# A change to a kernel

A Trainium2 kernel in raw Bass. Each change is traced through the code before it is run; then its result is given, and at the end why.

## The inputs

From the reference program:

~~~python
D_MODEL = 1024
BATCH = 1
SEQ = 1024
DEPTH = 1
DEC_BATCH = 8
DEC_SEQ = 1
PAST_LEN = 2048
PAGE_SIZE = 128
NSA_HEADS = 8
NSA_KV_HEADS = 2
NSA_GROUP = NSA_HEADS // NSA_KV_HEADS
HEAD_DIM = 64
ROPE_DIM = HEAD_DIM // 4
ROPE_THETA = 500000.0
CMP_BLOCK = 32
CMP_STRIDE = 16
SEL_BLOCK = 64
SEL_TOPN = 16
WINDOW = 512
Q_BLOCK = 128
FORCE_BONUS = 1000.0
N_NSA_ROWS = 4
DN_HEADS = 4
DN_HEAD_DIM = 128
DN_WIDTH = DN_HEADS * DN_HEAD_DIM
DN_CONV = 4
DN_CHUNK = 64
N_GROUPS = 4
EXPERTS_PER_GROUP = 8
N_EXPERTS = N_GROUPS * EXPERTS_PER_GROUP
TOP_K = 2
D_EXPERT = 512
MOE_BLOCK = 128
EPS = 1e-6
NSA_Q_COLS = NSA_HEADS * HEAD_DIM
NSA_KV_COLS = NSA_KV_HEADS * HEAD_DIM
SPLIT_SIZES = (NSA_Q_COLS,) + (NSA_KV_COLS,) * 6 + (NSA_HEADS * 3, 3 * DN_WIDTH, DN_HEADS, DN_HEADS, DN_WIDTH, D_MODEL, D_MODEL)
IN_COLS = sum(SPLIT_SIZES)
kernel_name = 'hybrid_nsa_gdn_hmoe_step'
~~~

The reference program's inputs, by name, type and shape:

~~~text
x_prompt: float32 [1, 1024, 1024]
x_sample: float32 [8, 1, 1024]
cache_nsa: float32 [1, 160, 128, 4, 2, 64]
page_table: int32 [8, 16]
state_win: float32 [1, 8, 512, 2, 2, 64]
state_dn_conv: float32 [1, 8, 3, 1536]
state_dn_S: float32 [1, 8, 4, 128, 128]
norm_mix: float32 [1, 1024]
w_in: float32 [1, 1024, 5408]
q_norm: float32 [1, 64]
k_norm: float32 [1, 3, 64]
cmp_pos: float32 [1, 2, 32, 64]
w_cmp: float32 [1, 2, 32, 64, 64]
dn_conv_w: float32 [1, 4, 1536]
dn_A_log: float32 [1, 4]
dn_dt_bias: float32 [1, 4]
dn_norm: float32 [1, 128]
w_proj_a: float32 [1, 512, 1024]
w_proj_b: float32 [1, 512, 1024]
w_out: float32 [1, 1024, 1024]
norm_ffn: float32 [1, 1024]
w_router_g: float32 [1, 1024, 4]
b_router_g: float32 [1, 4]
w_router_e: float32 [1, 1024, 32]
b_router_e: float32 [1, 32]
w_gate: float32 [1, 32, 1024, 512]
w_up: float32 [1, 32, 1024, 512]
w_down: float32 [1, 32, 512, 1024]
~~~

## The kernel

This version passes the check below. Parts that the changes do not touch are left out, as marked.

~~~python
from contextlib import ExitStack
import numpy as np
import concourse.bass as bass
from concourse import mybir
F32 = mybir.dt.float32
I32 = mybir.dt.int32
ALU = mybir.AluOpType
ACT = mybir.ActivationFunctionType
AX = mybir.AxisListType
P = 128
D = 1024
KD = D // P
# ... lines 13 to 15 left out
NT = TP // P
# ... lines 17 to 28 left out
NCP = 63
# ... lines 30 to 33 left out
Q0, KC0, VC0, KS0, VS0, KW0, VW0, NG0 = 0, 512, 640, 768, 896, 1024, 1152, 1280
# ... lines 35 to 37 left out
    cols, where, at = [], {}, 0
    def put(name, a):
        nonlocal at
        full = np.zeros((P, int(np.prod(a.shape[1:]))), np.float32)
        full[:a.shape[0]] = a.reshape(a.shape[0], -1)
        cols.append(full)
        where[name] = (at, full.shape[1])
        at += full.shape[1]
# ... lines 46 to 81 left out
    return np.concatenate(cols, axis=1).astype(np.float32), where
# ... lines 83 to 88 left out
    def at(self, name, offset, shape, dt=F32):
        self.n += 1
        return self.nc.alloc_sbuf_tensor_at(f"{name}_{self.n}", shape, dt, offset=offset)
# ... lines 92 to 105 left out
        self.L, self.start, self.end = L, start, end
# ... lines 107 to 120 left out
A_FREE = A_OA + DH * TT * 4
# ... lines 122 to 127 left out
A_SMALL = A_END - 4096
# ... lines 129 to 131 left out
        sem = L.signals.named("")
        x_loaded = [sem(f"n_x_loaded{i}") for i in range(3)]
        gain_loaded, squares_done, rs_ready, xn_ready, tp_done, ht_done, dve_step = map(
            sem, ("n_gain_loaded", "n_squares_done", "n_rs_ready", "n_xn_ready", "n_tp_done", "n_ht_done", "n_dve_step"))
# ... lines 136 to 141 left out
        rows = [P] * NT + [TS]
        block = ctx.enter_context(nc.Block())
        @block.sync
        def _(sp):
            sp.dma_start(g[:, :], gain.rearrange("(k p) -> p k", p=P), allow_slow_non_contiguous=True).then_inc(gain_loaded, 16)
            for t, n in enumerate(rows):
                if t >= 3:
                    sp.wait_ge(xn_ready, t - 2)
                src = x_p[0, t * P:(t + 1) * P, :] if t < NT else x_s[:, 0, :]
                sp.dma_start(x[0:n, t % 3, :], src).then_inc(x_loaded[t % 3], 16)
        @block.scalar
        def _(act):
            for t, n in enumerate(rows):
                act.wait_ge(x_loaded[t % 3], 16 * (t // 3 + 1))
                if t >= 1:
                    act.wait_ge(squares_done, t)
                nc.scalar.activation(junk[0:n, :], x[0:n, t % 3, :], ACT.Square, accum_out=ss[0:n, t:t + 1]).then_inc(squares_done, 1)
        @block.gpsimd
        def _(pool):
            for t, n in enumerate(rows):
                pool.wait_ge(squares_done, t + 1)
                pool.tensor_scalar(ss[0:n, t:t + 1], ss[0:n, t:t + 1], 1.0 / D, EPS, ALU.mult, ALU.add).then_inc(dve_step, 1)
                pool.wait_ge(dve_step, t + 1)
                pool.tensor_tensor(rs[0:n, t:t + 1], ss[0:n, t:t + 1], C["mhalf"][0:n, 0:1], ALU.pow).then_inc(rs_ready, 1)
# ... lines 166 to 197 left out
        sem = L.signals.named("")
# ... lines 199 to 205 left out
        units = []
        for c, (pieces, at) in enumerate(loads):
# ... lines 208 to 220 left out
        counts, done = [], [0, 0]
        for c, (pieces, _) in enumerate(loads):
# ... lines 223 to 227 left out
        block = ctx.enter_context(nc.Block())
# ... lines 229 to 254 left out
        def _(act):
            for i, (c, rows, n, m, t, dst) in enumerate(units):
                if i % 2 == 0:
                    act.wait_ge(mm_done, i + 1)
                    nc.scalar.copy(dst, source(i, c, rows, n)).then_inc(act_copied, 1)
        @block.vector
        def _(dve):
            for i, (c, rows, n, m, t, dst) in enumerate(units):
                if i % 2 == 1:
                    dve.wait_ge(mm_done, i + 1)
                    nc.vector.tensor_copy(dst, source(i, c, rows, n)).then_inc(dve_copied, 1)
class Steps:
    def __init__(self, engine, semaphore):
        self.engine, self.semaphore, self.n = engine, semaphore, 0
    def __call__(self, ins):
        self.n += 1
        ins.then_inc(self.semaphore, 1)
        self.engine.wait_ge(self.semaphore, self.n)
def block_conv(nc, L, PS, C, state_conv, conv_w, dnT, convT, out_conv_p, out_conv_s):
    NC = 12
    NR = 4 + 3 * TS
    ctx = ExitStack()
    with ctx:
        sem = L.signals.named("")
        rows_loaded, rows_tp, rows_copied, tail_tp, tail_copied, stored, conv_done, silu_done, sq_done, sum_done, sum_copied, root_done, diag_done, bcast_done, unit_done, dve_step = map(
            sem, ("c_rows_loaded", "c_rows_tp", "c_rows_copied", "c_tail_tp", "c_tail_copied", "c_stored", "c_conv_done",
                  "c_silu_done", "c_sq_done", "c_sum_done", "c_sum_copied", "c_root_done", "c_diag_done", "c_bcast_done", "c_unit_done", "c_dve_step"))
        rows = L.at("conv_rows", A_OB, [NR, NC * P])
# ... lines 283 to 288 left out
        units = [(c, j, t0, n) for c in range(8) for j, (t0, n) in enumerate(((0, 512), (512, 512), (TP, TS)))]
        block = ctx.enter_context(nc.Block())
# ... lines 291 to 303 left out
                ins = nc.tensor.transpose(PS[0][:, c * NR:(c + 1) * NR], rows[0:NR, c * P:(c + 1) * P], C["ident"][0:NR, 0:NR])
            ins.then_inc(rows_tp, 1)
            for c in range(NC):
                ins = nc.tensor.transpose(PS[1 + c // 4][0:3 + TS, (c % 4) * P:(c % 4 + 1) * P], dnT[:, c, TP - 3:TT], C["ident"][:, :])
# ... lines 308 to 372 left out
                    ins = nc.gpsimd.tensor_tensor(diag[:, u % 2], C["ident"].unsqueeze(1).to_broadcast([P, 4, P]),
                                                  rn[:, 32 * j + c:32 * j + 32:8].unsqueeze(2).to_broadcast([P, 4, P]), ALU.mult)
                else:
                    ins = nc.gpsimd.tensor_tensor(diag[0:TS, u % 2, 0, 0:TS], C["ident"][0:TS, 0:TS],
                                                  rn[0:TS, 64 + c:65 + c].to_broadcast([TS, TS]), ALU.mult)
                ins.then_inc(diag_done, 1)
        @block.scalar
        def _(act):
            act.wait_ge(tail_tp, 1)
            for c in range(NC):
                act.wait_ge(conv_done, c + 1)
                nc.scalar.activation(dnT[:, c, :], acc[:, c % 2, :], ACT.Silu).then_inc(silu_done, 1)
# ... lines 385 to 387 left out
        sem = L.signals.named("")
        loaded, dve_step, act_step = map(sem, ("d_loaded", "d_dve_step", "d_act_step"))
# ... lines 390 to 392 left out
        block = ctx.enter_context(nc.Block())
        cases = ((P, NT, R[:, :, RAB:RAB + 4], R[:, :, RAB + 4:RZ], ab_p), (TS, 1, Rs[:, RAB:RAB + 4].unsqueeze(1), Rs[:, RAB + 4:RZ].unsqueeze(1), ab_s))
        @block.sync
        def _(sp):
            sp.dma_start(par[:, 0:4], A_log.unsqueeze(0).to_broadcast([P, 4])).then_inc(loaded, 16)
            sp.dma_start(par[:, 4:8], dt_bias.unsqueeze(0).to_broadcast([P, 4])).then_inc(loaded, 16)
# ... lines 399 to 426 left out
        sem = L.signals.named("g_")
        gates_done, rows_tp, grow_done, kk_done, qk_done = map(sem, ("gates", "rows_tp", "grow", "kk", "qk"))
        w_done, w_copied, z_done, tu_done, mask_done, first_mask, t_init = map(sem, ("w", "w_copied", "z", "tu", "mask", "first_mask", "t_init"))
        first_tp, wT_done, wT_copied, vnew_done, vnew_copied, o_done, qs_scaled, s_done, s_ready = map(
            sem, ("first_tp", "wT", "wT_copied", "vnew", "vnew_copied", "o", "qs_scaled", "s", "s_ready"))
        d_in, d_exp, a_ready, qkd_ready, kv_ready, o_ready, dve_step, col_done, s_stored, small_ready = map(
            sem, ("d_in", "d_exp", "a_ready", "qkd_ready", "kv_ready", "o_ready", "dve_step", "col", "s_stored", "small"))
        t, u = Region(L, A_OA, A_END - 512), Region(L, A_OB, A_R)
        H4 = [P, DH, P]
        tg, D1, D2, Tm, Wb, wT, vnew, S, o, Bf = (t(n, H4) for n in ("tg", "D1", "D2", "T", "W", "wT", "vnew", "S", "o", "B_first"))
# ... lines 437 to 447 left out
        block = ctx.enter_context(nc.Block())
        bc = lambda m: m.unsqueeze(1).to_broadcast(H4)
        col = lambda m: m.unsqueeze(2).to_broadcast(H4)
# ... lines 451 to 464 left out
                    nc.tensor.transpose(PS[0][:, hs[h]], dnT[:, 4 + h, tok(c)], C["ident"])
                for h in heads:
                    ins = nc.tensor.transpose(PS[1][:, hs[h]], dnT[:, 8 + h, tok(c)], C["ident"])
# ... lines 468 to 481 left out
                    ins = nc.tensor.transpose(PS[3][:, hs[h]], Bf[:, h, :], C["ident"])
# ... lines 483 to 559 left out
                nc.gpsimd.tensor_tensor(Tm[:, :, :], bc(C["ident"]), Bf[:, :, :], ALU.subtract).then_inc(t_init, 1)
# ... lines 561 to 602 left out
                nc.vector.scalar_tensor_tensor(Um[i][:, :, :], v4(PS[3]), -1.0, bc(C["ident"]), ALU.mult, ALU.add).then_inc(tu_done, 1)
# ... lines 604 to 680 left out
        def _(sp):
            sp.wait_ge(s_ready, NT + 1)
            sp.dma_start(S_out.rearrange("h d e -> d h e"), S[:, :, :]).then_inc(s_stored, 16)
            sp.wait_ge(s_stored, 16)
def block_delta_sample(nc, L, PS, C, state_S, dnT, ab_s, Os, S_out):
    ctx = ExitStack()
    with ctx:
        sem = L.signals.named("e_")
        S_loaded = sem("S_loaded")
        S_stored = [sem("S_stored0"), sem("S_stored1")]
        diag_done, row_done, row_ready, kS_done, v_ready, vdiag_done, vb_done, T1_done, S_ready, o_done, o_copied, otp_done, dve_step = map(
# ... lines 692 to 705 left out
        block = ctx.enter_context(nc.Block())
# ... lines 707 to 718 left out
                nc.gpsimd.tensor_tensor(rdiag[:, i], C["ident"][0:TS, 0:TS].unsqueeze(1).to_broadcast([TS, DH, TS]),
                                        ab_s[0:TS, 0, 4 * i:4 * i + 4].unsqueeze(2).to_broadcast([TS, DH, TS]), ALU.mult).then_inc(diag_done, 1)
# ... lines 721 to 724 left out
                nc.gpsimd.tensor_tensor(diag[:, b % 2], C["ident"].unsqueeze(1).to_broadcast([P, DH, P]),
                                        vn[:, :, b].unsqueeze(2).to_broadcast([P, DH, P]), ALU.mult).then_inc(vdiag_done, 1)
# ... lines 727 to 750 left out
                ins = nc.tensor.transpose(PS[4][0:TS, h * P:(h + 1) * P], oT[:, h, :], C["ident"])
            ins.then_inc(otp_done, 1)
        @block.scalar
        def _(act):
            act.wait_ge(row_done, 1)
            nc.scalar.activation(row[:, 0], PS[3][:, 0:32].rearrange("p (h b) -> p h b", h=DH), ACT.Exp).then_inc(row_ready, 1)
            nc.scalar.copy(row[:, 1], PS[3][:, 32:64].rearrange("p (h b) -> p h b", h=DH)).then_inc(row_ready, 1)
# ... lines 758 to 781 left out
def block_delta_gate(nc, L, PS, C, dnT, Os, R, Rs, dn_norm, obT):
    ctx = ExitStack()
    with ctx:
        sem = L.signals.named("h_")
        loaded, silu_done, zg_done, sq_done, ss_done, mean_done, r_done, y_done, tp_done, copied, dve_step = map(
# ... lines 787 to 793 left out
        tiles = [(c, P, dnT[:, 8:12, c * P:(c + 1) * P], R[:, c, RZ:RW].rearrange("p (h n) -> p h n", h=DH)) for c in range(NT)]
        tiles.append((NT, TS, Os[:, :].rearrange("p (h n) -> p h n", h=DH), Rs[:, RZ:RW].rearrange("p (h n) -> p h n", h=DH)))
        block = ctx.enter_context(nc.Block())
        @block.sync
        def _(sp):
            sp.dma_start(gain[:, :], dn_norm.unsqueeze(0).to_broadcast([P, P])).then_inc(loaded, 16)
        @block.scalar
        def _(act):
            for c, n, o, z in tiles:
                nc.scalar.activation(z, z, ACT.Silu).then_inc(silu_done, 1)
            for c, n, o, z in tiles:
                act.wait_ge(tp_done, c + 1)
                nc.scalar.copy(obT[:, :, c * P:c * P + n], PS[c % 2][:, :].rearrange("p (h n) -> p h n", h=DH)[:, :, 0:n]).then_inc(copied, 1)
# ... lines 807 to 842 left out
                    ins = nc.tensor.transpose(PS[c % 2][:, h * P:h * P + n], y[0:n, c % 2, h, :], C["ident"][0:n, 0:n])
                ins.then_inc(tp_done, 1)
GROUPS = ((Q0, 8, 0), (KS0, 2, 8), (KW0, 2, 10))
def block_qk(nc, L, PS, C, q_norm, k_norm, state_win, R, Rs, gates_p, gates_s, qT, kT, kv_p, kv_s, win_p, win_s):
    ctx = ExitStack()
    with ctx:
        sem = L.signals.named("q_")
        loaded, sq_done, ss_done, mean_done, r_done, gain_ready, x_done, xg_done, rope_done, tp_done, act_copied, dve_copied, stored, passed, dve_step = map(
            sem, ("loaded", "sq", "ss", "mean", "r", "gain", "x", "xg", "rope", "tp", "act_copied", "dve_copied", "stored", "passed", "dve_step"))
        T = Region(L, A_MID, A_OA)
# ... lines 853 to 855 left out
        T = Region(L, A_FREE, A_SMALL)
# ... lines 857 to 860 left out
        block = ctx.enter_context(nc.Block())
# ... lines 862 to 934 left out
                    ins = nc.tensor.transpose(PS[2 * (c % 2)][:, j * P:j * P + n], pair, C["ident"][0:n, 0:n])
# ... lines 936 to 939 left out
                    ins = nc.tensor.transpose(PS[2 * (c % 2) + 1][:, j * P:j * P + n], x[:, at:at + P], C["ident"][0:n, 0:n])
                ins.then_inc(tp_done, 1)
        @block.scalar
        def _(act):
            nc.scalar.activation(gates_p[:, :, :], R[:, :, NG0:RAB], ACT.Sigmoid)
            nc.scalar.activation(gates_s[:, :], Rs[:, NG0:RAB], ACT.Sigmoid)
            for c, n, x in cases:
                act.wait_ge(tp_done, 2 * c + 1)
                nc.scalar.copy(qT[:, :, c * P:c * P + n], PS[2 * (c % 2)][:, :].rearrange("p (j n) -> p j n", j=4)[:, :, 0:n]).then_inc(act_copied, 1)
# ... lines 949 to 954 left out
def block_compress_prompt(nc, L, PS, C, cmp_pos, w_cmp, kT, cpos, kv_cmp):
    ctx = ExitStack()
    with ctx:
# ... lines 958 to 961 left out
        W = L.at("m_w", A_OA, [P, 2, 8, 2, 64])
        T = Region(L, A_FREE, A_SMALL)
        pos = T("m_pos", [32, P])
        posT = T("m_posT", [P, 32])
        X = T("m_X", [P, 2, 2, 64])
# ... lines 967 to 969 left out
        def _(sp):
            sp.dma_start(pos[:, :], cmp_pos.rearrange("i (q t) d -> (i q) (t d)", t=2)).then_inc(pos_loaded, 16)
            for i in range(2):
                for g in range(2):
                    for a in range(2):
                        sp.dma_start(Wg[64 * g:64 * g + 64, i, :, a, :], w_cmp[i, 16 * a:16 * a + 16].rearrange("l d e -> d l e")).then_inc(w_loaded, 16)
        @block.scalar
        def _(act):
            load_pair_weights(nc, act, w_cmp, W, pair_loaded)
            act.wait_ge(half_done, 1)
            v = PS[8].rearrange("p (b n) -> p b n", b=8)[:, 2:4, 0:128].rearrange("p g (i n) -> p g i n", i=2)
            nc.scalar.copy(X[64:P, :, :, 0:NCP], v[64:P, :, :, 1:NCP + 1]).then_inc(x_copied, 1)
        @block.tensor
        def _(pe):
            pe.wait_ge(pos_loaded, 16)
            nc.tensor.transpose(PS[0][:, 0:32], pos[:, :], C["ident"][0:32, 0:32]).then_inc(pos_tp, 1)
            pe.wait_ge(w_loaded, 128)
            for i in range(2):
                for l in range(16):
                    for g in range(2):
                        rows = slice(64 * g, 64 * g + 64)
                        ins = nc.tensor.matmul(PS[2 + g][:, 64 * i:64 * i + 64], Wg[rows, i, l, :, :].rearrange("p a e -> p (a e)"),
                                               kT[rows, 2 + i, l:l + 16 * NCP + 1:16], start=(l == 0), stop=(l == 15))
# ... lines 993 to 1002 left out
            for i in range(2):
                for g in range(2):
                    ins = nc.tensor.matmul(PS[4][0:NCP, P * i + 64 * g:P * i + 64 * g + 64], X[:, g, i, 0:NCP], twin[:, :], start=True, stop=True)
            ins.then_inc(kv_done, 1)
        @block.vector
        def _(dve):
            nc.vector.tensor_tensor(twin[:, :], C["ident"][:, 0:64], C["ident"][:, 64:P], ALU.add).then_inc(twin_ready, 1)
# ... lines 1010 to 1013 left out
            nc.vector.tensor_copy(X[0:64, :, :, 0:NCP], v[0:64, :, :, 0:NCP]).then_inc(x_copied, 1)
# ... lines 1015 to 1020 left out
            for i in range(2):
                nc.vector.tensor_tensor(kv_cmp[0:NCP, i, :], PS[4][0:NCP, P * i:P * i + P], cpos[0:NCP, i, :], ALU.add)
def block_cmp_norm(nc, L, PS, C, k_gain, n, B, kc, kcT, base, end, bank=0):
    ctx = ExitStack()
    with ctx:
        sem = L.signals.named(f"r{B}_")
        loaded, mean_done, r_done, k_ready, tp_done, copied, dve_step = map(sem, ("loaded", "mean", "r", "k_ready", "tp", "copied", "dve_step"))
        T = Region(L, base, end)
        gain = T("r_gain", [P, HD])
        sq = T("r_sq", [P, 2 * B, HD])
        mean, r = T("r_mean", [P, 2 * B]), T("r_r", [P, 2 * B])
        rot = [T(f"r_rot{i}", [P, 2 * B, ROT]) for i in range(4)]
# ... lines 1033 to 1035 left out
        def _(sp):
            sp.dma_start(gain[:, :], k_gain.unsqueeze(0).to_broadcast([P, HD])).then_inc(loaded, 16)
        @block.gpsimd
        def _(pool):
            pool.wait_ge(mean_done, 1)
            nc.gpsimd.tensor_tensor(r[0:n, :], mean[0:n, :], C["mhalf"][0:n, 0:1].to_broadcast([n, 2 * B]), ALU.pow).then_inc(r_done, 1)
        @block.vector
        def _(dve):
            step = Steps(dve, dve_step)
            step(nc.vector.tensor_tensor(sq[0:n], x, x, ALU.mult))
            step(nc.vector.tensor_reduce(mean[0:n, :], sq[0:n], AX.X, ALU.add))
# ... lines 1047 to 1056 left out
            nc.vector.tensor_tensor(rc, b, cos, ALU.mult)
            step(nc.vector.tensor_tensor(rd, a, sin, ALU.mult))
            nc.vector.tensor_tensor(a, ra, rb, ALU.subtract)
            nc.vector.tensor_tensor(b, rc, rd, ALU.add).then_inc(k_ready, 1)
            for s in range(B):
                dve.wait_ge(tp_done, s + 1)
                nc.vector.tensor_copy(kcT[:, s, 0:n], PS[bank + s % 2][:, 0:n]).then_inc(copied, 1)
        @block.tensor
        def _(pe):
            pe.wait_ge(k_ready, 1)
            for s in range(B):
                if s >= 2:
                    pe.wait_ge(copied, s - 1)
                nc.tensor.transpose(PS[bank + s % 2][:, 0:n], kc[:, s, :], C["ident"][0:n, 0:n]).then_inc(tp_done, 1)
def block_attend_prompt(nc, L, PS, C, qT, kT, kcT, kv_cmp, R, gates, oaT):
    NWT = WIN // P
    SEL, WINB, CMP, PW = 0, TP, TP + (NWT + 1) * P, TP + (NWT + 1) * P + 64
# ... lines 1074 to 1231 stand in the diff
        sem = L.signals.named("w_")
        zeroed, qbd_ready, loaded, other_loaded, tp_done, act_copied, dve_copied, s_done, new_done = map(
            sem, ("zeroed", "qbd", "loaded", "other_loaded", "tp", "act_copied", "dve_copied", "s", "new"))
        kw = L.at("w_k", A_R, [P, TS, WIN // P, P])
        kwT = L.at("w_kT", A_R + 16384, [P, TS, WIN])
        block = ctx.enter_context(nc.Block())
        @block.sync
        def _(sp):
            for b in range(TS):
                sp.dma_start(kw[:, b], state_win[b, :, 0:P].rearrange("(t p) c -> p t c", p=P)).then_inc(loaded, 16)
            sp.dma_start(pages[:, :], page_table.rearrange("(a b) n -> a (b n)", a=1)).then_inc(other_loaded, 16)
            sp.dma_start(g64[:, :], gates_s[:, :].rearrange("b (h i) -> b h i", i=3)).then_inc(other_loaded, 16)
            sp.wait_ge(other_loaded, 32)
        @block.gpsimd
        def _(pool):
            nc.gpsimd.memset(qbd[:, :, :], 0.0).then_inc(zeroed, 1)
            pool.wait_ge(zeroed, 1)
            for b in range(TS):
                nc.gpsimd.tensor_copy(qbd[0:64, b, 8 * b:8 * b + 4], qT[0:64, :, TP + b])
                ins = nc.gpsimd.tensor_copy(qbd[64:P, b, 8 * b + 4:8 * b + 8], qT[64:P, :, TP + b])
            ins.then_inc(qbd_ready, 1)
        @block.tensor
        def _(pe):
            pe.wait_ge(loaded, 16 * TS)
            for b in range(TS):
                if b >= 4:
                    pe.wait_ge((act_copied, dve_copied)[b % 2], (b - 4) // 2 + 1)
                for t in range(WIN // P):
                    ins = nc.tensor.transpose(PS[b % 4][:, t * P:(t + 1) * P], kw[:, b, t, :], C["ident"])
                ins.then_inc(tp_done, 1)
            pe.wait_ge(qbd_ready, 1)
            for b in range(TS):
                nc.tensor.matmul(PS[5][0:64, 0:2], qbd[:, b, :], kT[:, 0:2, TP + b], start=(b == 0), stop=(b == TS - 1))
# ... lines 1265 to 1267 left out
            ins.then_inc(s_done, 1)
        @block.scalar
        def _(act):
            for b in range(0, TS, 2):
                act.wait_ge(tp_done, b + 1)
                nc.scalar.copy(kwT[:, b, :], PS[b % 4]).then_inc(act_copied, 1)
        @block.vector
        def _(dve):
            for b in range(1, TS, 2):
                dve.wait_ge(tp_done, b + 1)
                nc.vector.tensor_copy(kwT[:, b, :], PS[b % 4]).then_inc(dve_copied, 1)
            dve.wait_ge(s_done, 1)
# ... lines 1280 to 1283 left out
def block_cache_keys(nc, L, PS, C, cache, pages, w_cmp, cpos, qbd, kcs, vcs):
    HP = NPAGE // 2
    ctx = ExitStack()
    with ctx:
        sem = L.signals.named("k_")
        loaded = [sem(f"loaded{i}") for i in range(3)]
        twin_ready, w_loaded, tp_done, act_copied, dve_copied, half_done, x_act, x_dve, s_done, kv_done, c_copied = map(
            sem, ("twin", "w_loaded", "tp", "act_copied", "dve_copied", "half", "x_act", "x_dve", "s", "kv", "c_copied"))
        X_ = Region(L, A_R, A_RS)
        W = X_("k_w", [P, 2, 8, 2, 64])
        T2 = [X_(f"k_T2{i}", [P, 2, 2, 8, P]) for i in range(2)]
        T3 = [X_(f"k_T3{i}", [P, PAST]) for i in range(2)]
        stage = [L.at(f"k_stage{i}", A_DN + 12288 * i, [P, HP, 3, P]) for i in range(3)]
        Y = Region(L, A_DN + 36864, A_OA - 2080)
        X = Y("k_X", [P, 4, P])
# ... lines 1299 to 1302 left out
        def copies(engine, parity, done):
            def copy(b, n):
                half, q = n // 6, n % 6
                engine.wait_ge(tp_done, QS * b + n + 1)
                src = PS[4 + n % 2]
                put = nc.scalar.copy if parity == 0 else nc.vector.tensor_copy
                at = 1024 * half + 512 * (q % 2)
                if b >= 2:
                    engine.wait_ge(half_done if q < 4 else s_done, b - 1)
                if q < 4:
                    s = src.rearrange("p (h q t) -> p t q h", q=8, t=2)
                    for g in range(2):
                        for t in range(2):
                            ins = put(T2[b % 2][64 * t:64 * t + 64, q // 2, g, :, at // 16:at // 16 + 32], s[64 * g:64 * g + 64, t])
                else:
                    ins = put(T3[b % 2][:, at:at + 512], src)
                ins.then_inc(done, 1)
            def halves(b):
                engine.wait_ge(half_done, b + 1)
                if b:
                    engine.wait_ge(kv_done, b)
                v = PS[6].rearrange("p (c n) -> p c n", c=4)
                if parity == 0:
                    nc.scalar.copy(X[64:P, :, 0:NCS], v[64:P, :, 1:NCS + 1]).then_inc(x_act, 1)
                else:
                    nc.vector.tensor_copy(X[0:64, :, 0:NCS], v[0:64, :, 0:NCS]).then_inc(x_dve, 1)
            def sums(b):
                engine.wait_ge(kv_done, b + 1)
# ... lines 1331 to 1341 left out
        def _(act):
            load_pair_weights(nc, act, w_cmp, W, w_loaded)
            copies(act, 0, act_copied)
        @block.sync
        def _(sp):
            for s, (b, half) in enumerate(steps):
                if s >= 3:
                    sp.wait_ge(tp_done, 6 * (s - 2))
# ... lines 1350 to 1353 left out
        def _(pe):
            def turn(b, n):
# ... lines 1356 to 1380 left out
            def scores(b, c):
                ins = nc.tensor.matmul(PS[c][0:64, :], qbd[:, b, :], T3[b % 2][:, 512 * c:512 * c + 512], start=(b == 0), stop=(b == TS - 1))
                if c == 3:
                    ins.then_inc(s_done, 1)
# ... lines 1385 to 1406 left out
        def _(dve):
            nc.vector.tensor_tensor(twin[:, :], C["ident"][:, 0:64], C["ident"][:, 64:P], ALU.add).then_inc(twin_ready, 1)
            copies(dve, 1, dve_copied)
def block_attend_sample(nc, L, PS, C, cache, pages, state_win, kcsT, vcs, qbd, snew, g64, sw, Rs, oaT):
    ctx = ExitStack()
    with ctx:
        sem = L.signals.named("b_")
        v_loaded, pool_v_loaded, vw_loaded = sem("v_loaded"), sem("pool_v_loaded"), sem("vw_loaded")
        c_done, grouped, g_copied, imp_done, ct_done, ct_copied, pd_done, pd_copied, pt_done, act_pt, dve_pt, o_done = map(
            sem, ("c", "grouped", "g_copied", "imp", "ct", "ct_copied", "pd", "pd_copied", "pt", "act_pt", "dve_pt", "o"))
        max_done, exp_done, p_ready, pg_ready, dve_step, pd_ready, o_copied, otp_done = map(
            sem, ("max", "exp", "p_ready", "pg_ready", "dve_step", "pd_ready", "o_copied", "otp"))
        X = Region(L, A_R, A_RS)
        v_lo = X("b_vlo", [P, 4, NPAGE, P])
        ss = X("b_ss", [64, PAST + 1])
        PT = X("b_PT", [P, NPAGE, 64])
        wT = X("b_wT", [P, WIN // P, 64])
        pc, pcg, pgT, pcT = X("b_pc", [64, P]), X("b_pcg", [64, P]), X("b_pgT", [P, 64]), X("b_pcT", [P, 64])
        score, top, msk = X("b_score", [64, 3, 40]), X("b_top", [64, 2, 8]), X("b_msk", [64, 40])
# ... lines 1426 to 1438 left out
        def _(sp):
            for b in range(4):
                load_values(sp, b, v_loaded)
            for b in range(TS):
                dst = vw_lo[:, b] if b < TS - 1 else vw_hi[:, 0]
                sp.dma_start(dst, state_win[b, :, P:2 * P].rearrange("(t p) c -> p t c", p=P)).then_inc(vw_loaded, 16)
        @block.gpsimd
        def _(pool):
            for b in (4, 5):
                load_values(pool, b, pool_v_loaded)
        @block.tensor
        def _(pe):
# ... lines 1451 to 1476 left out
            for b in range(TS):
                cols = slice(8 * b, 8 * b + 8)
# ... lines 1479 to 1553 left out
def block_merge(nc, L, PS, C, w_in, w_a, w_b, hT, oaT, obT, mixed):
    ctx = ExitStack()
    with ctx:
# ... lines 1557 to 1561 left out
        T = Region(L, A_R + 32768, A_R + 41856)
# ... lines 1563 to 1565 left out
        units = [(m, t0, n) for m in range(KD) for t0, n in THIRDS]
# ... lines 1567 to 1605 left out
        def _(dve):
            for u, (m, t0, n) in enumerate(units):
                for i in range(2):
                    dve.wait_ge(sig_done, 2 * u + i + 1)
                    nc.vector.tensor_tensor(sg[u % 2][:, i, 0:n], sg[u % 2][:, i, 0:n], PS[4 * (u % 2) + 2 + i][:, 0:n], ALU.mult).then_inc(t_done, 1)
        @block.gpsimd
        def _(pool):
            for u, (m, t0, n) in enumerate(units):
                pool.wait_ge(t_done, 2 * u + 2)
                nc.gpsimd.tensor_tensor(mixed[m][:, t0:t0 + n], sg[u % 2][:, 0, 0:n], sg[u % 2][:, 1, 0:n], ALU.add).then_inc(m_done, 1)
def block_out(nc, L, PS, C, x_p, x_s, w_out, norm_ffn, w_rg, w_re, b_rg, b_re, mixed, x1, h2_rows, logits):
    ctx = ExitStack()
    with ctx:
        sem = L.signals.named("o_")
        w_loaded, small_loaded, zeroed, zero_stored, mm_done, x1_done, sq_done, mean_done, r_done, xn_done, h2_done, tp_done, h2T_done, lg_done, lg_copied, bias_done = map(
# ... lines 1621 to 1624 left out
        Y = Region(L, A_DN, A_OA)
# ... lines 1626 to 1737 left out
def expert_weights(L, w_gate, w_up, w_down):
    sem = L.signals.named("f_")
    gu_loaded, d_loaded = ([sem(n + str(i)) for i in range(2)] for n in ("gu_loaded", "d_loaded"))
    W = [L.at(f"f_W{i}", A_W + 49152 * i, [P, 3 * 4096]) for i in range(2)]
# ... lines 1742 to 1750 left out
def block_route(nc, L, PS, C, logits, slot, weight, blocks, table, weights):
# ... lines 1752 to 1754 left out
    with ctx:
# ... lines 1756 to 1759 left out
        Y = Region(L, A_W + 49152, A_OA)
# ... lines 1761 to 1841 left out
        def _(sp):
            sp.wait_ge(blocks_ready, 1)
            e = sp.value_load(blocks[0:1, 0:1], min_val=0, max_val=NE - 1)
            load_gate_and_up(sp, 0, e)
            load_down(sp, 0, e)
        @block.scalar
        def _(act):
            act.wait_ge(exp_in, 1)
            nc.scalar.activation(ga[:, :, :], ga[:, :, :], ACT.Exp).then_inc(exp_done, 1)
            act.wait_ge(exp_in, 2)
            nc.scalar.activation(ex[:, :, :], ex[:, :, :], ACT.Exp).then_inc(exp_done, 1)
        @block.tensor
        def _(pe):
            pe.wait_ge(a_ready, 1)
            cols = lambda x: x.rearrange("p t e -> p (t e)")
            nc.tensor.matmul(PS[0][:, 0:NE * NT1], C["strictT"], cols(A[:, :, :]), start=True, stop=False)
            nc.tensor.matmul(PS[0][:, 0:NE * NT1], C["ones"], cols(before[:, 0:NT1, :]), start=False, stop=True)
            nc.tensor.matmul(PS[1][:, 0:NE], C["ones"], before[:, NT1, :], start=True, stop=True).then_inc(rank_done, 1)
# ... lines 1860 to 2040 left out
        def _(act):
            for t, n in tiles:
                if t >= 3:
                    act.wait_ge(y_done, t - 2)
                act.dma_start(r[t % 3][0:n, :, :], rows[t * P:t * P + n]).then_inc(got[t % 3], 16)
# ... lines 2046 to 2061 left out
def load_constants(nc, L, table):
    t = L.at("constants", A_CONST, [P, CONST.shape[1]])
    with nc.semaphore("constants_loaded") as loaded, nc.Block() as block:
        @block.sync
        def _(sp):
            sp.dma_start(t[:, :], table).then_inc(loaded, 16)
            sp.wait_ge(loaded, 16)
    return {name: t[:, a:a + n] for name, (a, n) in WHERE.items()}
def build(nc, I, O):
# ... lines 2071 to 2117 left out
    K = Region(L, A_OB, A_R)
# ... lines 2119 to 2148 left out
~~~

## The check

Each version is built for the chip and then run in the instruction-level simulator with its race detector on. The run must end, and the outputs must be finite and agree with the reference within bounds. A version can fail by a data race, a semaphore race, a deadlock, NaN or inf, wrong values, a read of memory that it has not written, or a refusal by the build. The simulator fills memory that was never written with NaN and refuses most reads of bytes that still belong to an earlier tile.

## Change 1, to the kernel above

~~~diff
--- before.py
+++ after.py
@@ -1074,158 +1074,249 @@
     ctx = ExitStack()
     with ctx:
         sem = L.signals.named("a_")
-        s_done, max_done, exp_done, scaled, tp_done, act_pt, dve_pt, pv_done, o_copied, dve_step = map(
-            sem, ("s", "max", "exp", "scaled", "tp", "act_pt", "dve_pt", "pv", "o_copied", "dve_step"))
+        s_done, max_done, exp_done, sc_ready, tp_done, act_pt, dve_pt, pv_done, fin_done, o_done, dve_step, pool_step = map(
+            sem, ("s", "max", "exp", "sc", "tp", "act_pt", "dve_pt", "pv", "fin", "o", "dve_step", "pool_step"))
         T = Region(L, A_MID - 2 * TT * 4, A_OA)
-        Pb = [T(f"a_P{i}", [P, PW]) for i in range(2)]
-        small = T("a_small", [P, 2, 16])
-        T = Region(L, A_FREE, A_SMALL)
-        PT = [T(f"a_PT{i}", [P, 14 * P]) for i in range(2)]
-        SLOT = (1, 2, 0)
-        units = [(i, g, j) for i in range(NT) for g in range(2) for j in range(4)]
-        def parts(i):
-            lo = max(0, i - NWT)
-            return lo, ((SEL, (i + 1) * P), (WINB, (i + 1 - lo) * P), (CMP, NCP))
-        def blocks(i):
-            lo, _ = parts(i)
-            return ([(SEL + k * P, P, 0, k) for k in range(i + 1)] + [(WINB + (k - lo) * P, P, 1, k) for k in range(lo, i + 1)]
-                    + [(CMP, NCP, 2, 0)])
+        T2 = Region(L, A_FREE, A_SMALL)
+        Pb = [T("a_P0", [P, 2, PW]), T2("a_P1", [P, 2, PW])]
+        PT = [T(f"a_PT{n}", [P, 4 * P])[:, :] for n in range(5)] + [R[:, t, 0:4 * P] for t in (4, 5, 6)]
+        RING = len(PT)
+        Bt = [R[:, t, 0:3 * P] for t in (0, 1)]
+        part_o = [R[:, t, 0:3 * P] for t in (2, 3)]
+        nmax, total, scale = (T2("a_" + n, [P, 2, 10]) for n in ("nmax", "total", "scale"))
+        S = [PS[8][:, 1024 * n:1024 * n + 1024].rearrange("p (g n) -> p g n", g=2) for n in range(2)]
+        units = [(i, j) for i in reversed(range(NT)) for j in range(4)]
+        NU = len(units)
+        def window(i):
+            return max(0, i - NWT)
+        def pieces(i):
+            segments = []
+            for branch, first in ((1, 0), (2, window(i))):
+                segments.append([[(branch, a, k, min(4, i + 1 - k), 0)] for a, k in enumerate(range(first, i + 1, 4))])
+            used = segments[1][-1][0][3] * P
+            if used + NCP <= 512:
+                segments[1][-1].append((0, 0, 0, 0, used))
+            else:
+                segments[1].append([(0, 0, 0, 0, 0)])
+            return segments
+        def width(part):
+            return part[3] * P if part[0] else NCP
+        def stat(branch, a):
+            return 2 * branch if a == 0 else 4 + 2 * branch
+        def at(i, branch, k):
+            return (CMP, SEL + k * P, WINB + (k - window(i)) * P)[branch]
         def quads(i):
-            b = blocks(i)
-            return [b[k:k + 4] for k in range(0, len(b), 4)]
-        S = PS[8]
-        sview = {0: lambda n: S[:, 0:n], 1: lambda n: S[:, 1024:1024 + n], 2: lambda n: S[:, 1024 + 640:1024 + 640 + n]}
-        first_quad = []
-        n = 0
-        for i, g, j in units:
-            first_quad.append(n)
-            n += len(quads(i))
+            sel = [(1, g, SEL + k * P, P, k) for k in range(i + 1) for g in range(2)]
+            rest = [(2, g, at(i, 2, k), P, k) for k in range(window(i), i + 1) for g in range(2)]
+            rest += [(0, g, CMP, NCP, 0) for g in range(2)]
+            a, b = ([x[n:n + 4] for n in range(0, len(x), 4)] for x in (sel, rest))
+            return [a, b + [None]]
+        stream = []
+        for u, (i, j) in enumerate(units):
+            for k in range(2):
+                for n, q in enumerate(quads(i)[k]):
+                    stream.append((u, k, n, q))
+        first_of = {}
+        for f, (u, k, n, q) in enumerate(stream):
+            first_of.setdefault((u, k), f)
+        on_act = [n == 0 and q is not None for u, k, n, q in stream]
+        real = [sum(1 for s in stream[:f] if s[3] is not None) for f in range(len(stream) + 1)]
+        copied = [sum(1 for a in on_act[:f + 1] if a == on_act[f]) for f in range(len(stream))]
+        last_of_unit = {u: max(f for f, s in enumerate(stream) if s[0] == u) for u in range(NU)}
+        piece_base = [0]
+        for i, j in units:
+            piece_base.append(piece_base[-1] + sum(len(s) for s in pieces(i)))
+        in_segment = lambda u, k: [f for f, s in enumerate(stream) if s[0] == u and s[1] == k]
         block = ctx.enter_context(nc.Block())
         @block.tensor
         def _(pe):
-            def scores(u):
-                i, g, j = units[u]
-                if u:
-                    pe.wait_ge(exp_done, u)
-                rows = slice(64 * g, 64 * g + 64)
-                q = qT[rows, j, i * P:(i + 1) * P]
-                lo, _ = parts(i)
-                for branch, first, last in ((0, 0, i), (1, lo, i)):
-                    width = (last + 1 - first) * P
-                    for c0 in range(0, width, 512):
-                        w = min(512, width - c0)
-                        out = sview[branch](width)[:, c0:c0 + w]
+            def score(u, k):
+                i, j = units[u]
+                seg = pieces(i)
+                n = piece_base[u] + k * len(seg[0])
+                for piece in seg[k]:
+                    s = S[n % 2]
+                    if n >= 2:
+                        pe.wait_ge(exp_done, n - 1)
+                    for part in piece:
+                        branch, a, k0, tiles, col = part
+                        w = width(part)
                         masks = []
-                        if c0 + w == width:
-                            masks.append((w - P, "causal"))
-                        if branch == 1 and i - first == NWT and c0 == 0:
-                            masks.append((0, "edge"))
-                        nc.tensor.matmul(out, q, kT[rows, branch, first * P + c0:first * P + c0 + w], start=True, stop=not masks)
-                        for m, (at, name) in enumerate(masks):
-                            nc.tensor.matmul(out[:, at:at + P], C["ident"], C[name], start=False, stop=(m == len(masks) - 1))
-                nc.tensor.matmul(sview[2](NCP), q, kcT[rows, 0, 0:NCP], start=True, stop=False)
-                nc.tensor.matmul(sview[2](NCP), C["ident"], C["cmpmask"][:, 64 * i:64 * i + NCP], start=False, stop=True).then_inc(s_done, 1)
-            def values(u):
-                i, g, j = units[u]
-                pe.wait_ge(scaled, u + 1)
-                f = first_quad[u]
-                for n, quad in enumerate(quads(i)):
-                    if f + n >= 2:
-                        m = f + n - 2
-                        pe.wait_ge((act_pt, dve_pt)[m % 2], m // 2 + 1)
-                    for k, (at, keys, _, _) in enumerate(quad):
-                        ins = nc.tensor.transpose(PS[4 + (f + n) % 2][0:keys, k * P:(k + 1) * P], Pb[u % 2][:, at:at + keys], C["ident"])
-                    ins.then_inc(tp_done, 1)
-                out = PS[6 + (u // 4) % 2]
-                if j == 0 and u >= 8:
-                    pe.wait_ge(o_copied, u // 4 - 1)
-                b = blocks(i)
-                for n, quad in enumerate(quads(i)):
-                    pe.wait_ge((act_pt, dve_pt)[(f + n) % 2], (f + n) // 2 + 1)
-                    for k, (at, keys, branch, kt) in enumerate(quad):
-                        v = kv_cmp[0:NCP, 1, :] if branch == 2 else R[:, kt, (VS0, VW0)[branch]:(VS0, VW0)[branch] + P]
-                        x = 4 * n + k
-                        ins = nc.tensor.matmul(out[:, j * P:(j + 1) * P], v, PT[u % 2][0:keys, x * P:(x + 1) * P], start=(x == 0), stop=(x == len(b) - 1))
+                        if branch == 0:
+                            masks.append((col, NCP, C["cmpmask"][:, 64 * i:64 * i + NCP]))
+                        else:
+                            if k0 + tiles == i + 1:
+                                masks.append((col + w - P, P, C["causal"]))
+                            if branch == 2 and k0 + NWT == i:
+                                masks.append((col, P, C["edge"]))
+                        for g in range(2):
+                            rows = slice(64 * g, 64 * g + 64)
+                            key = kT[rows, branch - 1, k0 * P:k0 * P + w] if branch else kcT[rows, 0, 0:NCP]
+                            ins = nc.tensor.matmul(s[:, g, col:col + w], qT[rows, j, i * P:(i + 1) * P], key, start=True, stop=not masks)
+                        for g in range(2):
+                            for m, (c, cols, mask) in enumerate(masks):
+                                ins = nc.tensor.matmul(s[:, g, c:c + cols], C["ident"], mask, start=False, stop=(m == len(masks) - 1))
+                    ins.then_inc(s_done, 1)
+                    n += 1
+            def turn(f):
+                u, k, n, quad = stream[f]
+                i, j = units[u]
+                if f >= 2:
+                    pe.wait_ge(act_pt if on_act[f - 2] else dve_pt, copied[f - 2])
+                bank = PS[4 + f % 2]
+                if quad is None:
+                    pe.wait_ge(sc_ready, u + 1)
+                    for b in range(3):
+                        for g in range(2):
+                            ins = nc.tensor.matmul(bank[64 * g:64 * g + 64, b * P:(b + 1) * P], scale[:, u % 2, 2 * b + g:2 * b + g + 1].to_broadcast([P, 64]),
+                                                   C["ident"], start=True, stop=True)
+                else:
+                    pe.wait_ge(exp_done, piece_base[u] + len(pieces(i)[0]) if k == 0 else piece_base[u + 1])
+                    for x, (branch, g, at, keys, kt) in enumerate(quad):
+                        ins = nc.tensor.transpose(bank[0:keys, x * P:(x + 1) * P], Pb[u % 2][:, g, at:at + keys], C["ident"])
+                ins.then_inc(tp_done, 1)
+            def weigh(f):
+                if f < 0 or stream[f][3] is None:
+                    return
+                u, k, n, quad = stream[f]
+                i, j = units[u]
+                if k == 0 and n == 0 and u >= 2:
+                    pe.wait_ge(fin_done, u - 1)
+                pe.wait_ge(act_pt if on_act[f] else dve_pt, copied[f])
+                for x, (branch, g, at, keys, kt) in enumerate(quad):
+                    if branch == 0:
+                        v, first, last = kv_cmp[0:NCP, 1, 64 * g:64 * g + 64], True, True
+                    else:
+                        c = (VS0, VW0)[branch - 1] + 64 * g
+                        v, first, last = R[:, kt, c:c + 64], kt == (0, window(i))[branch - 1], kt == i
+                    ins = nc.tensor.matmul(PS[6 + u % 2][64 * g:64 * g + 64, branch * P:(branch + 1) * P], v,
+                                           PT[real[f] % RING][0:keys, x * P:(x + 1) * P], start=first, stop=last)
                 ins.then_inc(pv_done, 1)
-            scores(0)
-            for u in range(len(units)):
-                if u + 1 < len(units):
-                    scores(u + 1)
-                values(u)
-        def copy_quad(engine, u, n, quad, done):
-            engine.wait_ge(tp_done, first_quad[u] + n + 1)
-            if n <= 1 and u >= 2:
-                engine.wait_ge(pv_done, u - 1)
-            src = PS[4 + (first_quad[u] + n) % 2]
-            full = len([b for b in quad if b[1] == P])
-            ins = None
-            pieces = []
-            if full:
-                pieces.append((P, 0, full))
-            if full < len(quad):
-                pieces.append((NCP, full, full + 1))
-            for rows, a, b in pieces:
-                dst, s = PT[u % 2][0:rows, (4 * n + a) * P:(4 * n + b) * P], src[0:rows, a * P:b * P]
-                ins = nc.scalar.copy(dst, s) if done is act_pt else nc.vector.tensor_copy(dst, s)
+            score(0, 0)
+            score(0, 1)
+            for u in range(NU):
+                for k in range(2):
+                    for n, f in enumerate(in_segment(u, k)):
+                        turn(f)
+                        if n == 0 and u + 1 < NU:
+                            score(u + 1, k)
+                        weigh(f - 2)
+            weigh(len(stream) - 2)
+            weigh(len(stream) - 1)
+        def copy_quad(engine, f):
+            u, k, n, quad = stream[f]
+            engine.wait_ge(tp_done, f + 1)
+            src = PS[4 + f % 2]
+            done = act_pt if on_act[f] else dve_pt
+            put = nc.scalar.copy if on_act[f] else nc.vector.tensor_copy
+            if quad is None:
+                if u >= 2:
+                    engine.wait_ge(fin_done, u - 1)
+                put(Bt[u % 2], src[:, 0:3 * P]).then_inc(done, 1)
+                return
+            if real[f] >= RING:
+                engine.wait_ge(pv_done, real[f] - RING + 1)
+            full = len([b for b in quad if b[3] == P])
+            for rows, a, b in ((P, 0, full), (NCP, full, len(quad))):
+                if b > a:
+                    ins = put(PT[real[f] % RING][0:rows, a * P:b * P], src[0:rows, a * P:b * P])
             ins.then_inc(done, 1)
         @block.vector
         def _(dve):
-            def maxima(u):
-                i, g, j = units[u]
-                dve.wait_ge(s_done, u + 1)
+            step = Steps(dve, dve_step)
+            def maxima(u, k):
+                i, j = units[u]
+                seg = pieces(i)
+                n = piece_base[u] + k * len(seg[0])
+                stats = nmax[:, u % 2]
+                for piece in seg[k]:
+                    dve.wait_ge(s_done, n + 1)
+                    for part in piece:
+                        branch, a, k0, tiles, col = part
+                        c = stat(branch, a)
+                        ins = nc.vector.tensor_reduce(stats[:, c:c + 2], S[n % 2][:, :, col:col + width(part)], AX.X, ALU.max, negate=True)
+                        if a:
+                            step(ins)
+                            c0 = stat(branch, 0)
+                            ins = nc.vector.tensor_tensor(stats[:, c0:c0 + 2], stats[:, c0:c0 + 2], stats[:, c:c + 2], ALU.min)
+                        if branch == 0 or a or i < 4:
+                            ins.then_inc(max_done, 1)
+                    n += 1
+            def scales(u):
+                i, j = units[u]
+                dve.wait_ge(exp_done, piece_base[u + 1])
                 if u >= 2:
-                    dve.wait_ge(exp_done, u - 1)
-                for b, (at, n) in enumerate(parts(i)[1]):
-                    ins = nc.vector.tensor_reduce(small[:, u % 2, SLOT[b]:SLOT[b] + 1], sview[b](n), AX.X, ALU.max, negate=True)
-                ins.then_inc(max_done, 1)
-            def scale(u):
-                i, g, j = units[u]
-                dve.wait_ge(exp_done, u + 1)
-                s = small[:, u % 2, :]
-                step(nc.vector.reciprocal(s[:, 8:11], s[:, 4:7]))
+                    dve.wait_ge(tp_done, last_of_unit[u - 2] + 1)
+                t, s = total[:, u % 2], scale[:, u % 2]
+                if i >= 4:
+                    step(nc.vector.tensor_tensor(t[:, 2:6], t[:, 2:6], t[:, 6:10], ALU.add))
+                step(nc.vector.reciprocal(s[:, 0:6], t[:, 0:6]))
                 if i == 0:
-                    step(nc.vector.tensor_scalar(s[:, 8:9], s[:, 8:9], C["cmpvalid"], None, ALU.mult))
-                step(nc.vector.tensor_tensor(s[:, 12:15], s[:, 8:11], gates[:, i, 3 * (4 * g + j):3 * (4 * g + j) + 3], ALU.mult))
-                for b, (at, n) in enumerate(parts(i)[1]):
-                    p = Pb[u % 2][:, at:at + n]
-                    ins = nc.vector.tensor_scalar(p, p, s[:, 12 + SLOT[b]:13 + SLOT[b]], None, ALU.mult)
-                ins.then_inc(scaled, 1)
-            def output(u):
-                i, g, j = units[u]
-                dve.wait_ge(pv_done, u + 1)
-                rows = slice(64 * g, 64 * g + 64)
-                nc.vector.tensor_copy(oaT[rows, :, i * P:(i + 1) * P], PS[6 + (u // 4) % 2][rows, :].rearrange("p (j n) -> p j n", j=4)).then_inc(o_copied, 1)
-            step = Steps(dve, dve_step)
-            maxima(0)
-            scale(0)
-            for u in range(len(units)):
-                for n, quad in enumerate(quads(units[u][0])):
-                    if (first_quad[u] + n) % 2:
-                        copy_quad(dve, u, n, quad, dve_pt)
-                if u + 1 < len(units):
-                    maxima(u + 1)
-                    scale(u + 1)
-                if u % 4 == 3:
-                    output(u)
+                    step(nc.vector.tensor_scalar(s[:, 0:2], s[:, 0:2], C["cmpvalid"], None, ALU.mult))
+                gate = gates[:, i, :].rearrange("p (g c) -> p c g", g=2)[:, 3 * j:3 * j + 3, :]
+                sv = s[:, 0:6].rearrange("p (b g) -> p b g", g=2)
+                nc.vector.tensor_tensor(sv, sv, gate, ALU.mult).then_inc(sc_ready, 1)
+            def finish(u):
+                f = last_of_unit[u]
+                dve.wait_ge(pv_done, real[f + 1])
+                dve.wait_ge(dve_pt, copied[f])
+                if u >= 2:
+                    dve.wait_ge(o_done, u - 1)
+                nc.vector.tensor_tensor(part_o[u % 2], PS[6 + u % 2][:, 0:3 * P], Bt[u % 2], ALU.mult).then_inc(fin_done, 1)
+            maxima(0, 0)
+            maxima(0, 1)
+            for u in range(NU):
+                for k in range(2):
+                    if u + 1 < NU:
+                        maxima(u + 1, k)
+                    for f in in_segment(u, k):
+                        if not on_act[f]:
+                            copy_quad(dve, f)
+                    if k == 0:
+                        scales(u)
+                        if u:
+                            finish(u - 1)
+            finish(NU - 1)
+        @block.gpsimd
+        def _(pool):
+            for u, (i, j) in enumerate(units):
+                pool.wait_ge(fin_done, u + 1)
+                o, t = oaT[:, j, i * P:(i + 1) * P], part_o[u % 2]
+                nc.gpsimd.tensor_tensor(o, t[:, 0:P], t[:, P:2 * P], ALU.add).then_inc(pool_step, 1)
+                pool.wait_ge(pool_step, u + 1)
+                nc.gpsimd.tensor_tensor(o, o, t[:, 2 * P:3 * P], ALU.add).then_inc(o_done, 1)
         @block.scalar
         def _(act):
-            def exps(u):
-                i, g, j = units[u]
-                act.wait_ge(max_done, u + 1)
+            def exps(u, k):
+                i, j = units[u]
+                seg = pieces(i)
+                n = piece_base[u] + k * len(seg[0])
                 if u >= 2:
-                    act.wait_ge(scaled, u - 1)
-                    act.wait_ge(tp_done, first_quad[u - 1])
-                s = small[:, u % 2, :]
-                for b, (at, n) in enumerate(parts(i)[1]):
-                    ins = nc.scalar.activation(Pb[u % 2][:, at:at + n], sview[b](n), ACT.Exp, bias=s[:, SLOT[b]:SLOT[b] + 1], accum_out=s[:, 4 + SLOT[b]:5 + SLOT[b]])
-                ins.then_inc(exp_done, 1)
-            exps(0)
-            for u in range(len(units)):
-                for n, quad in enumerate(quads(units[u][0])):
-                    if (first_quad[u] + n) % 2 == 0:
-                        copy_quad(act, u, n, quad, act_pt)
-                if u + 1 < len(units):
-                    exps(u + 1)
+                    act.wait_ge(tp_done, last_of_unit[u - 2] + 1)
+                    act.wait_ge(sc_ready, u - 1)
+                seen = 0
+                for piece in seg[k]:
+                    for m, part in enumerate(piece):
+                        branch, a, k0, tiles, col = part
+                        job = 3 * u + (3, 1, 2)[branch]
+                        if job > seen:
+                            act.wait_ge(max_done, job)
+                            seen = job
+                        c0, c, w, o = stat(branch, 0), stat(branch, a), width(part), at(i, branch, k0)
+                        for g in range(2):
+                            ins = nc.scalar.activation(Pb[u % 2][:, g, o:o + w], S[n % 2][:, g, col:col + w], ACT.Exp,
+                                                       bias=nmax[:, u % 2, c0 + g:c0 + g + 1], accum_out=total[:, u % 2, c + g:c + g + 1])
+                    ins.then_inc(exp_done, 1)
+                    n += 1
+            exps(0, 0)
+            exps(0, 1)
+            for u in range(NU):
+                for k in range(2):
+                    for f in in_segment(u, k):
+                        if on_act[f]:
+                            copy_quad(act, f)
+                    if u + 1 < NU:
+                        exps(u + 1, k)
 def block_window_keys(nc, L, PS, C, state_win, page_table, qT, kT, gates_s, qbd, snew, g64, pages, sw):
     ctx = ExitStack()
     with ctx:
~~~

### Trace

1. Hunk by hunk.
- Semaphores: `scaled` and `o_copied` go; `sc_ready`, `fin_done`, `o_done` and `pool_step` come.
- Buffers: `Pb[0]` and five `PT` tiles in `T`; `Pb[1]` and `nmax`, `total`, `scale` in `T2`; three more `PT`, `Bt` and `part_o` in `R[:, 0..6, 0:512]`.
- PSUM: `S[0]` is banks 0-1, `S[1]` banks 2-3, one bank per `g`; turns use 4-5, values 6-7.
- - Units become (i, j), i from 7 down to 0, 32 in all, with both groups inside; `pieces`, `stream` and counters are new, and `quads` is rewritten.
- Tensor: `score`, `turn`, `weigh`. Vector: `maxima`, `scales`, copies, `finish`. GpSimd: two adds into `oaT`. Scalar: `exps(u, k)` and copies.

2. Space. PW = 1024 + 640 + 64 = 1728, so a `Pb` tile is 13824 bytes. `T2` holds 13824 + 288 = 14112 bytes, where the old two PT tiles took 14336. `T` holds 13824 + 10240 = 24064 bytes, against 13952 before. The definitions of A_MID and A_DN are left out, so this total cannot be compared with its limit.

3. Does the overlay in `R` destroy live data? Columns 0:512 are Q0, the queries. The values read here are at VS0 = 896 and VW0 = 1152. Later printed readers take only `Rs`. `qT` is filled by an earlier block. Tiles 0-1, 2-3 and 4-6 are disjoint. Nothing printed still needs these bytes.

4. Pieces at i = 7: selected keys (k=0, 4 tiles) and (k=4, 4 tiles); window (k=3, 4 tiles), then (k=7, 1 tile, columns 0:128) with compressed keys at 128:191. At i = 3 the compressed part gets its own piece, since 512 + 63 > 512. At i = 0 there are two pieces. No segment has more than two pieces, matching two S slots. `stat` reaches 8, so columns 8:10 of 10.

5. Could `start=True` for the compressed part clear bits that the window masks need? Per part, the key matmuls are followed at once by that part's masks. The window's causal and edge masks finish before the compressed start. The PSUM page of the Trainium skill says a start clears bits of the whole bank in the quadrants written, not data. The scores survive. Edge fires only for k0 + 4 == i, causal only on the last tile, as before.

6. Maximum counts. For i >= 4 an a=0 reduce gives no increment, a=1 gives one after `min`, and compressed gives one: three per unit. For i < 4 each of three parts gives one. `job = 3*u + (3,1,2)[branch]` matches that order. `step(ins)` waits for the second reduce before `min` reads it.

7. Slot reuse in S: piece n waits `exp_done` n-1, so n-2 has been exponentiated, and that exponent waited for the reductions it needed, the compressed part included through job 3. `nmax[(u+1)%2]`: the first maximum follows `s_done`, whose piece waited for exponents through base[u+1]-2, at least base[u]-1. Unit u-1 is finished.

8. `total` is overwritten by unit u only after `sc_ready` u-1, which is `scales(u-2)`. `scale` is rewritten after `tp_done` of the None turn of u-2. The add folds 6:10 into 2:6, the right pairing. Gate column 12g + 3j + b equals the old 3*(4g+j)+b, in order compressed, selected, window.

9. Transposes. Turn f waits for the copy of f-2 through the engine's own running count. `Pb[u%2]` is rewritten after the last turn of u-2. PT slot r waits `pv_done` r-7, so quad r-8 has been read. A mixed quad copies 128 rows for full blocks and 63 for compressed ones, exactly what `weigh` reads. No unwritten bytes are read.

10. Values. Output is partitions 64g:64g+64, columns 128*branch. All selected matmuls precede the window start, and the window ends before the compressed start, so no open sum loses its bits; the two groups are in different quadrants. Bank 6+u%2 is restarted for u >= 2 after `fin_done` u-1, which is `finish(u-2)`. The None turn gives scale[n] along columns, so the product in `finish` scales each query. `finish` has one PSUM input. GpSimd touches only SBUF and waits `pool_step` between its adds; `part_o` is reused after `o_done` u-1.

11. Deadlock? Unit 0: score pieces 2 and 3 wait exp_done 1 and 2, supplied by exps(0,0). At segment (0,0) the tensor queue turns one quad, then scores pieces 4 and 5, needing exp_done 3 and 4. Middle: seg (u,1) turns, then scores (u+1,1), needing exps(u+1,0), which ACT issues after its (u,0) copy. DVE then takes maxima, copies, `scales(u)`, `finish(u-1)`; the last real quad of u-1 is weighed at the first turn of u, before any wait on that finish. For the last unit the two trailing `weigh` calls cover everything; one is the None no-op. No cycle appears.

12. Can ACT and DVE read one bank together? For i < 3 the window reduce increments `max_done`, then the compressed reduce reads the same bank, while ACT may already exponentiate window columns there. Nothing orders these two reads. The PSUM page of the Trainium skill says two engines reading one bank × quadrant at once collide on hardware. The old code signalled only after all reductions. The same bytes are not written by either, so an ordinary data-race check has no conflicting pair; only a check of bank read pairs would object. This remains open.

13. Weighing. Counts, ring, statistics and accumulation groups all close. The riskiest access for values is the restart of PS[6+u%2], closed by `pe.wait_ge(fin_done, u - 1)`. The remaining doubt is the read-read bank overlap of step 12, then the unseen limit of `T`. The forecast leans to a pass, with a bank conflict as the main alternative.

Verdict before the run: it passes the check (chance of passing: 62 in 100).

### Result

The version failed with a data race.

~~~text
PsumBankConflict: PSUM bank conflict (core 0): Activation READ(psum) and the earlier DVE READ(psum) both use PSUM bank 2, partitions 0-31, and nothing orders them: the earlier instruction is DVE instruction #565 and engine Activation is only synchronized with DVE instructions through #564.
Prior Instruction I-7482 : DVE TensorReduce out=[dt.float32@a_nmax_108_4936_set:[[20, 128], [1, 2]]] in=[dt.float32@psum_set+1152:[[4096, 128], [512, 2], [1, 63]]] op=AluOpType.max axis=AxisListType.X negate=True  update:S[a_max]++1
Current Instruction I-8623 : ACT Activation out=[dt.float32@a_P0_101_4929_set+1536:[[3456, 128], [1, 128]], dt.float32@a_total_109_4937_set+8:[[20, 128], [1, 1]]] in=[dt.float32@psum_set+1024:[[4096, 128], [1, 128]], dt.float32@a_nmax_108_4936_set+4:[[20, 128], [1, 1]], 1, 0] func=ActivationFunctionType.Exp 
~~~

## Trying a fix

Step 12 found this overlap, but named only i < 3. Here `a_P0` offset 1536 and `a_total` offset 8 mean the second window part, i >= 4: ACT reads 1024 while DVE #565 reduces 1152, unordered past #564. ACT needs the mixed piece's last maximum; waiting there covers both cases.

~~~diff
--- before.py
+++ after.py
@@ -1299,5 +1299,5 @@
                     for m, part in enumerate(piece):
                         branch, a, k0, tiles, col = part
-                        job = 3 * u + (3, 1, 2)[branch]
+                        job = 3 * u + (3, 1, 2)[piece[-1][0]]
                         if job > seen:
                             act.wait_ge(max_done, job)
~~~

A mixed piece ends with branch 0, so its first exponential waits for 3u + 3, after the compressed reduction; pure pieces keep their counts. The score of the mixed piece waits only for exponentials two pieces back, so the longer wait closes no cycle. No increment or buffer changes. A later race or wrong value could still have been hidden behind this early stop, but the recounted slot reuse and accumulation groups favour a pass. Chance of passing: 82 in 100.

The patched version passed the check.

The run confirms that ordering every exponential of a mixed piece behind the compressed maximum clears the reported pair; the patched version was not run on a chip. It cures the fault and adds no needless order, giving up only the overlap of the window exponentials with the compressed reduction. Moving the window's `max_done` increment behind that reduction on DVE would be another place, untested.

## Why change 1 failed

The rule comes from the message: two engines' reads of one PSUM bank and partition range need an order between them. The old kernel incremented `max_done` only after all three reductions.

A chip would be exposed too (not run). The PSUM page of the Trainium skill counts reads against reads as a collision, with status 1004 and mostly wrong reader data.

The trace in hindsight. Step 12 found the pattern but misjudged its weight. It cited the page that calls such reads a collision, then said "only a check of bank read pairs would object" and left the matter open. The result shows that the race detector is such a check, so the unordered pair was ground to forecast a failure.

The step also limited the overlap to i < 3. Step 4 had already placed the window tile at columns 0:128 and the compressed scores at 128:191 of one piece at i = 7, and step 6 had the `min` increment coming before the compressed reduce. Joining these two shows the pair from unit 0 on, and in every unit with i from 4 to 7.

Step 13 then called the restart of `PS[6+u%2]` the riskiest access for values, and kept the bank overlap only as the remaining doubt.

To carry over. When one wait for all the maxima of a unit is split into waits per part, check that any two accesses by different engines to one PSUM bank in the same 32-partition quadrant, reads included, are ordered one way or the other; different columns do not separate them. Here the patch has the mixed piece's reductions finish before the other engine's first read of that piece.
